# A change to a kernel

A Trainium2 kernel in Tile for eight cores. Each change is traced through the code before it is run; then its result is given, and at the end why.

## The inputs

From the reference program:

~~~python
D_MODEL = 1024
BATCH = 1
SEQ = 512
DEPTH = 2
HEAD_DIM = 64
SC_WIDTH = 512
SC_TAPS = 3
DA_HEADS = 8
DA_WIDTH = DA_HEADS * HEAD_DIM
DA_PAIRS = ((128, 1), (512, 4), (2048, 16))
CC_WIDTH = 512
CC_TAPS = 31
SB_HEADS = 8
SB_WIDTH = SB_HEADS * HEAD_DIM
BLOCK_Q = 128
D_FF = 2816
FFN_TAPS = 3
REL_BUCKETS = 32
REL_MAX_DIST = 2048
EPS = 1e-6
N_EVEN = (DEPTH + 1) // 2
N_ODD = DEPTH // 2
EVEN_IN = 3 * SC_WIDTH + 3 * DA_WIDTH
EVEN_MIX = SC_WIDTH + DA_WIDTH
ODD_IN = 2 * CC_WIDTH + 3 * SB_WIDTH
ODD_MIX = CC_WIDTH + SB_WIDTH
kernel_name = "hybrid_shortconv_dilated_conformer_stickbreak"
_drawn_inputs = setup_float32
def setup_float32(seed: int = 0) -> dict:
    key = jax.random.key(0)
    ks = jax.random.split(key, 20)
    nrm = lambda k, shape, scale: jax.random.normal(k, shape, jnp.float32) * scale
    return {
        "x": nrm(ks[0], (BATCH, SEQ, D_MODEL), 1.0),
        "norm_g": 1.0 + nrm(ks[1], (DEPTH, 4, D_MODEL), 0.05),
        "rel_bias": nrm(ks[2], (REL_BUCKETS, DA_HEADS), 0.5),
        "w_in_even": nrm(ks[3], (N_EVEN, D_MODEL, EVEN_IN), D_MODEL ** -0.5),
        "w_out_even": nrm(ks[4], (N_EVEN, EVEN_MIX, D_MODEL), EVEN_MIX ** -0.5),
        "w_sc": nrm(ks[5], (N_EVEN, SC_TAPS, SC_WIDTH), SC_TAPS ** -0.5),
        "w_in_odd": nrm(ks[6], (N_ODD, D_MODEL, ODD_IN), D_MODEL ** -0.5),
        "w_out_odd": nrm(ks[7], (N_ODD, ODD_MIX, D_MODEL), ODD_MIX ** -0.5),
        "w_cc": nrm(ks[8], (N_ODD, CC_TAPS, CC_WIDTH), CC_TAPS ** -0.5),
        "b_cc": nrm(ks[9], (N_ODD, CC_WIDTH), 0.02),
        "ln_cc_g": 1.0 + nrm(ks[10], (N_ODD, CC_WIDTH), 0.05),
        "ln_cc_b": nrm(ks[11], (N_ODD, CC_WIDTH), 0.02),
        "w_up": nrm(ks[12], (DEPTH, D_MODEL, 2 * D_FF), D_MODEL ** -0.5),
        "w_ffn_conv": nrm(ks[13], (DEPTH, FFN_TAPS, D_FF), FFN_TAPS ** -0.5),
        "b_ffn_conv": nrm(ks[14], (DEPTH, D_FF), 0.02),
        "w_down": nrm(ks[15], (DEPTH, D_FF, D_MODEL), D_FF ** -0.5),
    }
def setup_float32(seed=0):
    import zlib
    import numpy as np
    out = dict(_drawn_inputs(seed))
    spreads = {}
    factors = {'b_cc': 3.66, 'ln_cc_b': 7.483, 'b_ffn_conv': 3.616}
    for name, (base, spread) in spreads.items():
        noise = np.random.default_rng([zlib.crc32(name.encode()), seed]).standard_normal(out[name].shape)
        drawn = base * np.exp(spread * noise) if base else spread * noise
        out[name] = __import__('jax').numpy.asarray(drawn.astype(out[name].dtype))
    for name, factor in factors.items():
        out[name] = (out[name] * factor).astype(out[name].dtype)
    return out
def setup_inputs():
    return {k: jnp.asarray(v).astype(jnp.bfloat16) for k, v in setup_float32(0).items()}
~~~

## The kernel

This version passes the check below. Parts that the changes do not touch are left out, as marked.

~~~python
import math
import ml_dtypes
import numpy as np
import concourse.bass as bass
import concourse.tile as tile
from concourse import masks, mybir
BF = mybir.dt.bfloat16
F32 = mybir.dt.float32
ACT = mybir.ActivationFunctionType
ALU = mybir.AluOpType
AX = mybir.AxisListType
GROUPS = [list(range(8))]
P = 128
S = 512
RW = 64
EPS = 1e-6
NEG = -1e30
WT = (128, 128, 96)
# ... lines 19 to 28 left out
def _bias_table():
    d = 511 - np.arange(640)
    dd = np.maximum(d, 1).astype(np.float32)
    large = 16 + (np.log(dd / np.float32(16)) / np.float32(math.log(128)) * np.float32(16)).astype(np.int32)
    large = np.minimum(large, 31)
    b = np.where(d < 16, d, large)
    cnt = (d <= 128).astype(int) + (d % 4 == 0) + (d % 16 == 0)
    ok = (d >= 0) & (cnt > 0)
    t = np.zeros((34, 640), np.float32)
    for x in range(640):
        if ok[x]:
            t[b[x], x] = 1.0
            hi = np.float32(ml_dtypes.bfloat16(math.log(cnt[x])))
            t[32, x] = hi
            t[33, x] = math.log(cnt[x]) - hi
        else:
            t[32, x] = NEG
    return t.astype(ml_dtypes.bfloat16)
def kernel(tc: tile.TileContext, ins: dict, outs: list) -> None:
    nc = tc.nc
    V, A, G, T, SY = nc.vector, nc.scalar, nc.gpsimd, nc.tensor, nc.sync
    x_in = ins["x"][0]
    out = outs[0][0]
    pid = SY.partition_id()
    def gate(dma, after):
        tc.add_manual_dep(
            dma.ins,
            after.ins.name,
            mybir.DependencyInfo(mybir.DependencyClass.Sync, mybir.DependencyReason.DATA),
            reason="gate",
        )
    with tc.manual_schedule(), tc.sbuf_pool(name="cst", bufs=1) as cst, tc.sbuf_pool(name="wk", bufs=1) as wk, tc.sbuf_pool(
        name="wbig", bufs=4
# ... lines 62 to 274 stand in the diff
        rtile("ev", [P, 8, RW])
        for l in range(2):
            for t in range(3):
                rtile(f"f{l}{t}", [P, 8, RW])
        for b in range(3):
            for q in range(3):
                rtile(f"h{b}{q}", [P, 8, 4 if q == 2 else 2, RW])
        rtile("cc", [RW, 8, RW])
        ydr = cst.tile([P, 8, RW], BF, name="r_yd")
# ... lines 284 to 290 stand in the diff
                cc.wait_inc(semof[n], inc, acquire=[rap(n)])
            def gather(n, src, pat):
                inc = cc.remote_dma_broadcast_einops(rap(n), src, remote_sem=semof[n], repeat=pat)
# ... lines 294 to 305 stand in the diff
            def biasmm(a):
                N = (a + 1) * P
                sps[a] = ps(acc)
                for h in range(2):
                    T.matmul(sps[a][:, :N], lhsT=flip[:], rhs=Wt[:, h, P * (3 - a) :], start=h == 0, stop=False, skip_group_check=True)
# ... lines 311 to 318 stand in the diff
            A.activation(qT[64:128], pT[0][64:128], ACT.Copy, scale=0.125)
            gb = wk.tile([RW, S], F32, name="gb", tag="f", bufs=4)
            A.activation(gb[:], pT[0][0:64], ACT.Copy)
            pt = ps(aux, (RW, 3), BF)
            T.transpose(pt[:], rowsS[:], ident[0:3, 0:3])
            colS = wk.tile([RW, 3], F32, name="colS")
            V.tensor_copy(colS[:], pt[:])
            dsc = cst.tile([RW, 3, RW], BF, name="dsc")
            for t in range(3):
                V.tensor_scalar(out=dsc[:, t], in0=ident[0:64, 0:64], scalar1=colS[:, t : t + 1], scalar2=None, op0=ALU.mult)
            biasmm(3)
            biasmm(2)
            qk(3, False)
            qk(2, False)
# ... lines 333 to 339 stand in the diff
            early_cm.__exit__(None, None, None)
            ysE = wk.tile([P, 8, RW], BF, name="ysE")
            den = wk.tile([P, 4], F32, name="den")
            nmx = wk.tile([P, 4], F32, name="nmx")
            rdn = wk.tile([P, 4], F32, name="rdn")
            prs = {}
            up = wk.tile([RW, 2 + S], BF, name="up")
            for a in QO:
                N = (a + 1) * P
                V.reduce_max(nmx[:, a : a + 1], sps[a][:, :N], axis=AX.X, negate=True)
                prs[a] = wk.tile([P, S], BF, name="pr", bufs=4)
                A.activation(prs[a][:, :N], sps[a][:, :N], ACT.Exp, bias=nmx[:, a : a + 1], accum_out=den[:, a : a + 1])
            A.activation(vT[64:128], pT[2][64:128], ACT.Copy)
            V.memset(up[:, 0:2], 0.0)
            vr = wk.tile([P, 4, RW], BF, name="vr")
            pv = ps(aux, (P, 4, RW), BF)
            oT = ps(aux)
            def pnorm(a):
                N = (a + 1) * P
                V.reciprocal(rdn[:, a : a + 1], den[:, a : a + 1])
                V.tensor_scalar(out=prs[a][:, :N], in0=prs[a][:, :N], scalar1=rdn[:, a : a + 1], scalar2=None, op0=ALU.mult)
            pps, pts = {}, {}
            def ptrans(a, pr):
                pps[a] = ps(acc, (P, 4, P), BF)
                for b in range(a + 1):
                    T.transpose(pps[a][:, b], pr[:, b * P : (b + 1) * P], ident[:])
            def pevac(a, eng):
                pts[a] = wk.tile([P, 4, P], BF, name="pTs", bufs=4)
                if eng is A:
                    A.activation(pts[a][:, : a + 1], pps[a][:, : a + 1], ACT.Copy)
                else:
                    V.tensor_copy(pts[a][:, : a + 1], pps[a][:, : a + 1])
            def pv_mm(a, oT, vr):
                for b in range(a + 1):
                    T.matmul(oT[64:128, a * P : a * P + P], lhsT=vr[:, b], rhs=pts[a][:, b], start=b == 0, stop=b == a, skip_group_check=True)
# ... lines 375 to 378 left out
            for b in range(4):
                T.transpose(pv[:, b], vT[64:128, b * P : (b + 1) * P], ident[64:128, 64:128])
# ... lines 381 to 383 left out
            V.tensor_tensor(up[:, 2:], pT[2][0:64], gc[:], op=ALU.mult)
            V.tensor_copy(vr[:], pv[:])
            pevac(0, V)
            cps = ps(acc)
            for t in range(3):
                T.matmul(cps[0:64, :], lhsT=dsc[:, t], rhs=up[:, t : t + S], start=t == 0, stop=t == 2)
            V.tensor_tensor(ysE[0:64].rearrange("p s f -> p (s f)"), cps[0:64, :], gb[:], op=ALU.mult)
            pv_mm(3, oT, vr)
            for a in (2, 1, 0):
                pv_mm(a, oT, vr)
            A.activation(ysE[64:128].rearrange("p s f -> p (s f)"), oT[64:128, :], ACT.Copy)
# ... lines 395 to 413 stand in the diff
                A.activation(sq[:], xT[:], ACT.Square, accum_out=sx[:])
                xxc["s"] = sx
# ... lines 416 to 424 stand in the diff
                for o, c0, n in ((0, 256, 64), (128, 320, 32)):
                    for h in range(2):
                        eng.tensor_copy(wab[:, :, o + h * n : o + h * n + n], wup[l][:, :, h * 352 + c0 : h * 352 + c0 + n])
# ... lines 428 to 436 stand in the diff
                n = {0: 0, 1: 0}
                tot = sum(len(it) * len(cs) for it, cs in groups) // 2
                for items, cs in groups:
                    for l, w in items:
                        for c in cs:
                            for h in range(2):
                                c0 = h * 512 + c * 256
                                T.matmul(mix[c][h * 64 : h * 64 + 64, 0:256], lhsT=l, rhs=w[:, c0 : c0 + 256], start=n[c] == 0, stop=n[c] == tot - 1, skip_group_check=True)
                            n[c] += 1
                return mix
            def root(sp):
                sdv = wk.tile([P, 1], F32, name="sd", bufs=4)
                A.activation(sdv[:], sp, ACT.Sqrt, bias=epst[:])
                rsv = wk.tile([P, 1], F32, name="rs", bufs=4)
                V.reciprocal(rsv[:], sdv[:])
                return rsv
            CS = (slice(0, 256), slice(256, 512))
            def norm_res(mix, j, b, nxt_act):
                last = b is None
                wz = ps(acc)
                sq = wk.tile([P, S], BF, name="nsq", bufs=1)
                ssv = wk.tile([P, 2], F32, name="ssv", bufs=2)
                st = wk.tile([P, 2, 2], F32, name="st", bufs=2)
                tg = wk.tile([P, S], F32, name="tg", tag="f", bufs=4)
                tx = wk.tile([P, 256], BF, name="tx")
                tgg = wk.tile([P, S], BF, name="tgg")
# ... lines 463 to 471 stand in the diff
                    A.activation(sq[:, CS[c]], tg[:, CS[c]], ACT.Square, accum_out=st[:, 0, c : c + 1])
                A.activation(sq[:, CS[0]], mix[0][:, 0:256], ACT.Square, accum_out=ssv[:, 0:1])
                scale(0)
                if not last:
                    xdot(0)
                A.activation(sq[:, CS[1]], mix[1][:, 0:256], ACT.Square, accum_out=ssv[:, 1:2])
                for c in range(2):
                    T.matmul(sp1[:], lhsT=pair[:], rhs=ssv[:, c : c + 1], start=c == 0, stop=c == 1)
                if not last:
                    tsq(0)
                scale(1)
                if not last:
                    xdot(1)
                rsv = root(sp1[:])
                if last:
                    xf = []
                    for h in range(2):
                        xf.append(late.tile([P, 256], BF, name=f"xf{h}"))
                        V.scalar_tensor_tensor(out=xf[h][:], in0=tg[:, CS[h]], scalar=rsv[:], in1=xT[:, CS[h]], op0=ALU.mult, op1=ALU.add)
                    return xf
                tsq(1)
                warm(wz, 3)
                w1 = wk.tile([P, 6], F32, name="w1", bufs=2)
                xg = wk.tile([P, S], BF, name="xg")
                def newx(c):
                    V.scalar_tensor_tensor(out=xg[:, CS[c]], in0=tgg[:, CS[c]], scalar=rsv[:], in1=xgp[:, CS[c]], op0=ALU.mult, op1=ALU.add)
                V.scalar_tensor_tensor(out=w1[:, 1:3], in0=st[:, 0], scalar=rsv[:], in1=st[:, 1], op0=ALU.mult, op1=ALU.add, accum_out=w1[:, 3:4])
                T.matmul(sp2[:], lhsT=pair[:], rhs=w1[:, 3:4], start=True, stop=True)
                newx(0)
                newx(1)
# ... lines 502 to 555 stand in the diff
                        elif n == "B":
                            for h in range(2):
                                T.matmul(tl[n][h * 64 : h * 64 + 64, 0:256], lhsT=wab[:, k, 128:192], rhs=r[:, h * 4 : h * 4 + 4], **kw)
                        else:
                            c0 = (352 if n[0] == "u" else 0) + int(n[1]) * P
                            T.matmul(tl[n][:], lhsT=w[:, k, c0 : c0 + P], rhs=r, **kw)
                def tap(t, i, sl=slice(0, P)):
                    return colB[sl, t * 6 + l * 3 + i : t * 6 + l * 3 + i + 1]
                def bias(t, sl=slice(0, P)):
                    return colB[sl, 18 + 2 * t + l : 19 + 2 * t + l]
                for ks in KP[:2]:
                    for n in names[:4]:
                        mm(n, ks)
                if l == 0:
                    xx_mm()
                    xx_fin()
                gp = wk.tile([96, 2 + S], BF, name="gp", bufs=1)
                V.memset(gp[:, 0:2], 0.0)
                mm("A", KP[2])
                A.activation(gp[0:64, 2:], tl["A"][0:64], ACT.Copy)
                mm("B", KP[2])
                A.activation(gp[64:96, 2:258], tl["B"][0:32, 0:256], ACT.Copy)
                A.activation(gp[64:96, 258:], tl["B"][64:96, 0:256], ACT.Copy)
                cv2 = late.tile([P, S], F32, name="r", bufs=4)[0:96]
                s96 = slice(0, 96)
# ... lines 581 to 595 left out
                def conv(t):
# ... lines 597 to 601 left out
                    sl = wk.tile([P, S], F32, name="sl", tag="f", bufs=4)
                    A.activation(sl[:], cv[:], ACT.Silu, bias=bias(t))
                    return sl
                def fin_t(t, sl):
                    at = wk.tile([P, 8, RW], BF, name="at", bufs=3)
                    V.tensor_tensor(at[:].rearrange("p s f -> p (s f)"), tl[f"u{t}"][:], sl[:], op=ALU.mult)
                    a2a(f"f{l}{t}", at[:])
                for k in KP:
                    mm("u0", k)
                sl0 = conv(0)
                for k in KP:
                    mm("u1", k)
                s64, s32 = slice(0, 64), slice(64, 96)
                sx = wk.tile([P, S], F32, name="sl", tag="f", bufs=4)
                sy = wk.tile([P, 256], F32, name="sy", tag="f", bufs=4)
                A.activation(sx[64:128], cv2[0:64], ACT.Silu, bias=bias(2, s64))
                sl1 = conv(1)
                A.activation(sy[32:64], cv2[64:96, 0:256], ACT.Silu, bias=bias(2, s32))
                A.activation(sy[96:128], cv2[64:96, 256:], ACT.Silu, bias=bias(2, s32))
                at = wk.tile([P, 8, RW], BF, name="at", bufs=3)
                V.tensor_tensor(at[0:64].rearrange("p s f -> p (s f)"), tl["A"][64:128], sx[64:128], op=ALU.mult)
                preload(ACT.Sqrt)
                fin_t(1, sl1)
                for h in range(2):
                    c = slice(32 + h * 64, 64 + h * 64)
# ... lines 627 to 637 stand in the diff
            for j, pos in ((0, 0), (1, 1), (2, 2), (3, 3), (4, 4)):
                fi.append(lambda j=j, pos=pos: SY.dma_start(out=wio[:, :, pos], in_=wsrc[:, :, j, bass.ds(pid, 1), :].rearrange("p k r c -> p k (r c)")))
            wout1, fw = load_wout(ins["w_out_odd"][0])
            wup[1], fu = load_up(1)
            wdn[1], fd = load_down(1)
            issue(fi + fw[0:1], gf)
            gh = norm_res(mix, 3, 1, ACT.Sigmoid)
            set_xx()
            issue(fw[1:] + fu[0:3], gh)
            G2 = late.tile([P, S + 30], BF, name="G2")
            V.memset(G2[0:64, 0:30], 0.0)
            V.memset(G2[64:128, 0:29], 0.0)
            V.memset(G2[64:128, 541:542], 0.0)
            pO = [ps(acc) for _ in range(2)]
            pV = ps(acc)
# ... lines 653 to 662 stand in the diff
            V.tensor_copy(G2[64:128, 29:541], G2[0:64, 30:542])
            A.activation(qT[64:128], pO[1][0:64], ACT.Copy, scale=0.125)
            A.activation(kT[64:128], pO[1][64:128], ACT.Copy)
            ysC = late.tile([RW, 8, RW], BF, name="ysC")
            ysD = late.tile([P, 8, RW], BF, name="ysD")
            sps = {}
            for a in QO:
                sps[a] = ps(acc)
            cps = ps(acc)
            def conv_cc(i0, i1):
                for i in range(i0, i1):
                    for h in range(2):
                        T.matmul(cps[h * 64 : h * 64 + 64, 0:256], lhsT=dcc[:, i], rhs=G2[:, 2 * i + h * 256 : 2 * i + h * 256 + 256], start=i == 0, stop=i == 15, skip_group_check=True)
# ... lines 676 to 681 left out
            xx_mm()
            mixO = [ps(aux)]
            warm(mixO[0], 6)
# ... lines 685 to 777 left out
            mix = rowproj([(odit, (0,)), (odit, (1,))], mixO)
            gh = norm_res(mix, 5, 2, ACT.Silu)
            issue(fd[4:], gh)
            mix, _ = ffn(1, 2)
            xf = norm_res(mix, 7, None, None)
        fin = wbig.tile([P, 2, 8, 512], BF, tag="big", name="fin")
        with tc.collective(replica_groups=GROUPS, shared_outs=[fin[:, h, :, 0:256] for h in range(2)], sems=2) as c2:
            for h in range(2):
                inc = c2.remote_dma_broadcast_einops(fin[:, h, :, 0:256], xf[h][:], remote_sem=c2.sems[h], repeat="R p f -> S p R f")
                c2.wait_inc(c2.sems[h], inc, acquire=[fin[:, h, :, 0:256]])
# ... lines 788 to 795 left out
~~~

## The check

Each version is built for the chip and then run in the instruction-level simulator with its race detector on. The run must end, and the outputs must be finite and agree with the reference within bounds. A version can fail by a data race, a semaphore race, a deadlock, NaN or inf, wrong values, a read of memory that it has not written, or a refusal by the build. The simulator fills memory that was never written with NaN and refuses most reads of bytes that still belong to an earlier tile. Tile gives a tile its slot at its first write; tiles of one tag take their slots in the order in which the code first writes them, while other ready work may be reordered; a deadlock over slots is found when the kernel is built.

## Change 1, to the kernel above

~~~diff
--- before.py
+++ after.py
@@ -62,213 +62,6 @@
     ) as wbig, tc.psum_pool(name="acc", bufs=6) as acc, tc.psum_pool(name="aux", bufs=2) as aux:
         def ps(pool, shape=(P, S), dt=F32):
             return pool.tile(list(shape), dt, tag="b", name="psb")
-        early_cm = tc.sbuf_pool(name="early", bufs=1)
-        early = early_cm.__enter__()
-        xt = []
-        for i in range(4):
-            t = early.tile([P, 1024], BF, name=f"x{i}")
-            SY.dma_start(out=t[:], in_=x_in[i * P : (i + 1) * P, :])
-            xt.append(t)
-        rb34 = early.tile([34, 1], BF, name="rb34")
-        V.memset(rb34[:], 1.0)
-        zer = cst.tile([P, S], BF, name="zer")
-        V.memset(zer[:], 0.0)
-        epst = cst.tile([P, 1], F32, name="epst")
-        V.memset(epst[:], EPS)
-        scr = cst.tile([P, 1], F32, name="scr")
-        gsc = cst.tile([1, 1], BF, name="gsc")
-        avg = cst.tile([RW, RW], BF, name="avg")
-        V.memset(avg[:], 1.0 / 512)
-        rowsS = early.tile([3, RW], BF, name="rowsS")
-        rowsB = early.tile([P, P], BF, name="rowsB")
-        V.memset(rowsB[:], 0.0)
-        G.dma_start(out=rb34[0:32, :], in_=ins["rel_bias"][:, :])
-        oh = early.tile([34, 640], BF, name="oh")
-        tab = nc.inline_tensor(_bias_table(), name="biastab")
-        G.dma_start(out=oh[:], in_=tab[:])
-        rowsA = early.tile([8, P], BF, name="rowsA")
-        G.dma_start(out=rowsA[:], in_=ins["norm_g"][0, 0].rearrange("(n p) -> n p", p=P))
-        def preload(f):
-            A.activation(scr[:], epst[:], f)
-        preload(ACT.Sqrt)
-        wie = early.tile([P, 8, 3, 2, RW], BF, name="wie")
-        wsrc = ins["w_in_even"][0].rearrange("(k p) (h m r c) -> p k h m r c", p=P, h=2, m=3, r=8)
-        for m in (1, 0, 2):
-            for h in (1, 0):
-                SY.dma_start(out=wie[:, :, m, h, :], in_=wsrc[:, :, h, m, bass.ds(pid, 1), :].rearrange("p k r c -> p k (r c)"))
-        ident = cst.tile([P, P], BF, name="ident")
-        masks.make_identity(nc, ident[:])
-        flip = cst.tile([P, P], BF, name="flip")
-        G.memset(flip[:], 0.0)
-        G.affine_select(out=flip[:], in_=flip[:], compare_op=ALU.not_equal, fill=1.0, base=-127, pattern=[[1, P]], channel_multiplier=1)
-        wf = ins["w_ffn_conv"]
-        bf_ = ins["b_ffn_conv"]
-        wcc = ins["w_cc"][0]
-        rowl = [
-            (rowsS[:], ins["w_sc"][0]),
-            (rowsB[0:6, :], wf[:, :, 0:128].rearrange("l t c -> (l t) c")),
-            (rowsB[6:12, :], wf[:, :, 128:256].rearrange("l t c -> (l t) c")),
-            (rowsB[12:18, 0:96], wf[:, :, 256:352].rearrange("l t c -> (l t) c")),
-            (rowsB[27:42, :].rearrange("i (b c) -> i b c", b=2), wcc[0:30, :].rearrange("(i b) c -> i b c", b=2)),
-            (rowsB[42:43, 0:64], wcc[30:31, :]),
-        ]
-        for t in range(3):
-            rowl.append((rowsB[18 + 2 * t : 20 + 2 * t, 0 : WT[t]], bf_[:, t * 128 : t * 128 + WT[t]]))
-        for h in range(2):
-            rowl.append((rowsB[43:44, h * 64 : h * 64 + 64], ins["b_cc"][:, :]))
-        rowl.append((rowsB[44:52, 0:64], ins["ln_cc_g"][0].rearrange("(r c) -> r c", c=64)))
-        rowl.append((rowsB[52:60, 0:64], ins["ln_cc_b"][0].rearrange("(r c) -> r c", c=64)))
-        for o_, i_ in rowl[:6]:
-            G.dma_start(out=o_, in_=i_)
-        def warm(tl, n):
-            for _ in range(n):
-                T.matmul(tl[:, 0:S], lhsT=zer[:, 0:P], rhs=zer[:], start=True, stop=True, skip_group_check=True)
-        wz = ps(aux)
-        warm(wz, 9)
-        gc0 = early.tile([P, 8], BF, name="gc0")
-        bp = ps(aux, (P, 5))
-        bh = early.tile([P, 10], BF, name="bh")
-        bvh = early.tile([10, P], BF, name="bvh")
-        bdr = nc.dram_tensor("bias_rows", [2, 640], BF, kind="Internal")
-        def bias_mm():
-            for c in range(5):
-                T.matmul(bp[:, c : c + 1], lhsT=oh[:, c * P : c * P + P], rhs=rb34[:], start=True, stop=True)
-        def bias_split():
-            V.tensor_copy(bh[:, 0:5], bp[:])
-            V.tensor_sub(bh[:, 5:10], bp[:], bh[:, 0:5])
-        def bias_row():
-            pt = ps(aux, (P, P), BF)
-            T.transpose(pt[0:10], bh[:], ident[:])
-            pg = ps(acc, (P, 8), BF)
-            T.transpose(pg[:], rowsA[:], ident[0:8, 0:8])
-            return pt, pg
-        def bias_out(pt, pg):
-            V.tensor_copy(bvh[:], pt[0:10])
-            V.tensor_copy(gc0[:], pg[:])
-            SY.dma_start(out=bdr.rearrange("h (c p) -> (h c) p", p=P), in_=bvh[:])
-        hT = early.tile([P, 8, S], BF, name="hT")
-        ss = early.tile([P, 4], F32, name="xss")
-        sd = early.tile([P, 4], F32, name="xsd")
-        rs = early.tile([P, 4], F32, name="xrs")
-        xns, pts = {}, {}
-        def square(i):
-            if i == 1:
-                sq = early.tile([P, 1024], BF, name="xn", bufs=3)
-                V.scalar_tensor_tensor(out=sq[:], in0=xt[i][:], scalar=1.0, in1=xt[i][:], op0=ALU.mult, op1=ALU.mult, accum_out=ss[:, i : i + 1])
-            else:
-                sq = early.tile([P, 1024], BF, name="xsq")
-                A.activation(sq[:], xt[i][:], ACT.Square, accum_out=ss[:, i : i + 1])
-        def root(i):
-            A.activation(sd[:, i : i + 1], ss[:, i : i + 1], ACT.Sqrt, bias=epst[:], scale=1.0 / 1024)
-        def xnorm(i):
-            V.reciprocal(rs[:, i : i + 1], sd[:, i : i + 1])
-            xns[i] = early.tile([P, 1024], BF, name="xn", bufs=3)
-            V.tensor_scalar(out=xns[i][:], in0=xt[i][:], scalar1=rs[:, i : i + 1], scalar2=None, op0=ALU.mult)
-        def xtrans(i):
-            pts[i] = ps(acc, (P, 8, P), BF)
-            for k in range(8):
-                T.transpose(pts[i][:, k], xns[i][:, k * P : (k + 1) * P], ident[:])
-        def fold(m, eng, k0=0, k1=8):
-            w = wie[:, k0:k1, m].rearrange("p k h c -> p k (h c)")
-            eng.tensor_tensor(w, w, gc0[:, k0:k1].unsqueeze(2).to_broadcast([P, k1 - k0, P]), op=ALU.mult)
-        square(0)
-        root(0)
-        square(1)
-        bias_mm()
-        square(2)
-        root(1)
-        root(2)
-        square(3)
-        root(3)
-        xnorm(0)
-        xtrans(0)
-        bias_split()
-        bt = bias_row()
-        warm(wz, 1)
-        xnorm(1)
-        xtrans(1)
-        bias_out(*bt)
-        warm(wz, 1)
-        xnorm(2)
-        xtrans(2)
-        warm(wz, 1)
-        xnorm(3)
-        xtrans(3)
-        warm(wz, 2)
-        V.tensor_copy(hT[:, :, 0:P], pts[0][:])
-        A.activation(hT[:, :, P : 2 * P], pts[1][:], ACT.Copy)
-        fold(1, G)
-        A.activation(hT[:, :, 2 * P : 3 * P], pts[2][:], ACT.Copy)
-        V.tensor_copy(hT[:, :, 3 * P :], pts[3][:])
-        preload(ACT.Exp)
-        fold(0, V)
-        for o_, i_ in rowl[6:]:
-            G.dma_start(out=o_, in_=i_)
-        fold(2, G)
-        xo_b = early.tile([P, S], BF, name="xo_b")
-        for h in range(2):
-            SY.dma_start(out=xo_b[h * 64 : h * 64 + 64, :], in_=x_in[bass.ds(pid * RW, RW), h * 512 : h * 512 + 512])
-        MK = cst.tile([P, S], BF, name="MK")
-        G.memset(MK[:], 0.0)
-        G.affine_select(out=MK[:], in_=MK[:], compare_op=ALU.is_gt, fill=1.0, base=384, pattern=[[-1, S]], channel_multiplier=1)
-        xT = cst.tile([P, S], F32, name="xT")
-        G.tensor_copy(xT[:], xo_b[:])
-        def load_wout(w):
-            t = wbig.tile([P, 8, 1024], BF, tag="big", name="wout")
-            src = w.rearrange("(h r p) n -> h p r n", h=2, p=64)
-            return t, [
-                (lambda h=h, q=q: SY.dma_start(out=t[h * 64 : h * 64 + 64, q * 4 : q * 4 + 4], in_=src[h, :, q * 4 : q * 4 + 4]))
-                for q in range(2)
-                for h in range(2)
-            ]
-        def load_up(l):
-            t = cst.tile([P, 8, 704], BF, name=f"wup{l}")
-            src = ins["w_up"][l].rearrange("(k p) n -> p k n", p=P)
-            return t, [
-                (
-                    lambda h=h, q=q: SY.dma_start(
-                        out=t[:, q * 4 : q * 4 + 4, h * 352 : h * 352 + 352],
-                        in_=src[:, q * 4 : q * 4 + 4, bass.ds(pid * 352 + h * 2816, 352)],
-                    )
-                )
-                for q in range(2)
-                for h in range(2)
-            ]
-        def load_down(l):
-            src = ins["w_down"][l].rearrange("(r c) n -> c r n", c=352)
-            ts, fs = [], []
-            for t in range(3):
-                w = wbig.tile([P, 8, 1024], BF, tag="big", name="wdn")
-                for q in range(4):
-                    fs.append(
-                        lambda w=w, t=t, q=q: SY.dma_start(
-                            out=w[0 : WT[t], q * 2 : q * 2 + 2], in_=src[t * 128 : t * 128 + WT[t], q * 2 : q * 2 + 2]
-                        )
-                    )
-                ts.append(w)
-            return ts, fs
-        def issue(fs, after=None):
-            for i, f in enumerate(fs):
-                d = f()
-                if after is not None:
-                    gate(d, after)
-        def tock():
-            return G.memset(gsc[:], 0.0)
-        wout0, fs = load_wout(ins["w_out_even"][0])
-        issue(fs[0:1])
-        Wt = cst.tile([P, 2, S], BF, name="Wt")
-        for h in range(2):
-            SY.dma_start(out=Wt[:, h], in_=bass.AP(tensor=bdr, offset=h * 640, ap=[[1, P], [1, S]]))
-        issue(fs[1:])
-        gbc = cst.tile([P, 7, S], BF, name="gbc")
-        for h in range(2):
-            SY.dma_start(
-                out=gbc[h * 64 : h * 64 + 64],
-                in_=bass.AP(tensor=ins["norm_g"], offset=1024 + h * 512, ap=[[0, 64], [1024, 7], [1, S]]),
-            )
-        wup = [None, None]
-        wup[0], fs = load_up(0)
-        issue(fs)
         recv = {}
         def rtile(name, shape):
             recv[name] = cst.tile(shape, BF, name="r_" + name)
@@ -284,7 +77,9 @@
         recv["yd"] = ydr
         def rap(n):
             return recv[n][64:128] if n == "yd" else (recv[n][0:96] if n[0] == "f" and n[-1] == "2" else recv[n][:])
-        with tc.collective(replica_groups=GROUPS, shared_outs=[rap(n) for n in recv], sems=len(recv)) as cc:
+        for q in range(3):
+            recv[f"i{q}"] = recv[f"h2{q}"]
+        with tc.collective(replica_groups=GROUPS, shared_outs=[rap(n) for n in recv if n[0] != "i"], sems=len(recv)) as cc:
             semof = {n: cc.sems[i] for i, n in enumerate(recv)}
             def a2a(n, src):
                 inc = cc.remote_dma_broadcast_einops(rap(n), src, remote_sem=semof[n], rearrange="R p S f -> S p R f")
@@ -294,12 +89,208 @@
                 cc.wait_inc(semof[n], inc, acquire=[rap(n)])
             def bcn(ap, n=8):
                 return ap.unsqueeze(1).to_broadcast([ap.shape[0], n, RW])
+            early_cm = tc.sbuf_pool(name="early", bufs=1)
+            early = early_cm.__enter__()
+            xo_b = early.tile([P, S], BF, name="xo_b")
+            for h in range(2):
+                SY.dma_start(out=xo_b[h * 64 : h * 64 + 64, :], in_=x_in[bass.ds(pid * RW, RW), h * 512 : h * 512 + 512])
+            gr = early.tile([16, S], BF, name="gr")
+            A.dma_start(out=gr[:], in_=ins["norm_g"].rearrange("l j (h n) -> (l j h) n", h=2))
+            rb34 = early.tile([34, 1], BF, name="rb34")
+            V.memset(rb34[:], 1.0)
+            zer = cst.tile([P, S], BF, name="zer")
+            V.memset(zer[:], 0.0)
+            epst = cst.tile([P, 1], F32, name="epst")
+            V.memset(epst[:], EPS)
+            scr = cst.tile([P, 1], F32, name="scr")
+            gsc = cst.tile([1, 1], BF, name="gsc")
+            A.dma_start(out=rb34[0:32, :], in_=ins["rel_bias"][:, :])
+            oh = early.tile([34, 640], BF, name="oh")
+            tab = nc.inline_tensor(_bias_table(), name="biastab")
+            A.dma_start(out=oh[:], in_=tab[:])
+            def preload(f):
+                A.activation(scr[:], epst[:], f)
+            preload(ACT.Sqrt)
+            wie = early.tile([P, 8, 3, 2, RW], BF, name="wie")
+            wsrc = ins["w_in_even"][0].rearrange("(k p) (h m r c) -> p k h m r c", p=P, h=2, m=3, r=8)
+            def load_in(m, h):
+                return SY.dma_start(out=wie[:, :, m, h, :], in_=wsrc[:, :, h, m, bass.ds(pid, 1), :].rearrange("p k r c -> p k (r c)"))
+            for m in (1, 0):
+                for h in (1, 0):
+                    load_in(m, h)
+            ident = cst.tile([P, P], BF, name="ident")
+            masks.make_identity(nc, ident[:])
+            selg = early.tile([16, 8, 2, RW], BF, name="selg")
+            G.memset(selg[:], 0.0)
+            G.affine_select(out=selg[:], in_=selg[:], compare_op=ALU.not_equal, fill=1.0, base=0, pattern=[[-2, 8], [-1, 2], [0, RW]], channel_multiplier=1)
+            flip = cst.tile([P, P], BF, name="flip")
+            G.memset(flip[:], 0.0)
+            G.affine_select(out=flip[:], in_=flip[:], compare_op=ALU.not_equal, fill=1.0, base=-127, pattern=[[1, P]], channel_multiplier=1)
+            pair = cst.tile([P, P], F32, name="pair")
+            for a in range(2):
+                for b in range(2):
+                    V.tensor_scalar(out=pair[a * 64 : a * 64 + 64, b * 64 : b * 64 + 64], in0=ident[a * 64 : a * 64 + 64, a * 64 : a * 64 + 64], scalar1=1.0 / 1024, scalar2=None, op0=ALU.mult)
+            avg = cst.tile([RW, RW], BF, name="avg")
+            V.memset(avg[:], 1.0 / 512)
+            rowsS = early.tile([3, RW], BF, name="rowsS")
+            rowsB = early.tile([P, P], BF, name="rowsB")
+            V.memset(rowsB[:], 0.0)
+            def warm(tl, n):
+                for _ in range(n):
+                    T.matmul(tl[:, 0:S], lhsT=zer[:, 0:P], rhs=zer[:], start=True, stop=True, skip_group_check=True)
+            wz = ps(acc)
+            warm(wz, 4)
+            gbc = cst.tile([P, 8, S], BF, name="gbc")
+            def gain(j, eng):
+                pg = ps(aux)
+                T.matmul(pg[:], lhsT=selg[:, j].rearrange("p h r -> p (h r)"), rhs=gr[:], start=True, stop=True)
+                if eng is A:
+                    A.activation(gbc[:, j], pg[:], ACT.Copy)
+                else:
+                    V.tensor_copy(gbc[:, j], pg[:])
+            sx0 = early.tile([P, 1], F32, name="sx0")
+            sq0 = early.tile([P, S], BF, name="sq0")
+            A.activation(sq0[:], xo_b[:], ACT.Square, accum_out=sx0[:])
+            gain(0, V)
+            xg0 = early.tile([P, S], BF, name="xg0")
+            V.tensor_tensor(xg0[:], xo_b[:], gbc[:, 0], op=ALU.mult)
+            xxc = {}
+            xxc["p"] = spx = ps(acc, (P, 1))
+            T.matmul(spx[:], lhsT=pair[:], rhs=sx0[:], start=True, stop=True)
+            sd0 = early.tile([P, 2], F32, name="sd0")
+            A.activation(sd0[:, 0:1], spx[:], ACT.Sqrt, bias=epst[:])
+            V.reciprocal(sd0[:, 1:2], sd0[:, 0:1])
+            warm(wz, 2)
+            def send(b, src, rs):
+                hh = wk.tile([P, S], BF, name="hh")
+                hs = wk.tile([P, 4, 2, RW], BF, name="hs", bufs=1)
+                pth = []
+                for q in range(3):
+                    j0, j1 = q, (q + 1 if q < 2 else 4)
+                    c = slice(j0 * P, j1 * P)
+                    V.tensor_scalar(out=hh[:, c], in0=src[:, c], scalar1=rs, scalar2=None, op0=ALU.mult)
+                    pt = ps(acc, (P, j1 - j0, P), BF)
+                    pth.append(pt)
+                    for j2 in range(j0, j1):
+                        T.transpose(pt[:, j2 - j0], hh[:, j2 * P : j2 * P + P], ident[:])
+                for q in range(3):
+                    j0, j1 = q, (q + 1 if q < 2 else 4)
+                    dst = hs[:, j0:j1].rearrange("p j h f -> p (j h f)")
+                    sc = pth[q][:].rearrange("p a f -> p (a f)")
+                    if q == 1:
+                        A.activation(dst, sc, ACT.Copy)
+                    else:
+                        V.tensor_copy(dst, sc)
+                    gather(f"{b}{q}", hs[:, j0:j1].rearrange("p j h f -> p (j h) f"), "R p k f -> S p R k f")
+                return tock()
+            def tock():
+                return G.memset(gsc[:], 0.0)
+            gi = send("i", xg0, sd0[:, 1:2])
+            bp = ps(aux, (P, 5))
+            bh = early.tile([P, 10], BF, name="bh")
+            bvh = early.tile([10, P], BF, name="bvh")
+            bdr = nc.dram_tensor("bias_rows", [2, 640], BF, kind="Internal")
+            for c in range(5):
+                T.matmul(bp[:, c : c + 1], lhsT=oh[:, c * P : c * P + P], rhs=rb34[:], start=True, stop=True)
+            V.tensor_copy(bh[:, 0:5], bp[:])
+            V.tensor_sub(bh[:, 5:10], bp[:], bh[:, 0:5])
+            pt = ps(aux, (P, P), BF)
+            T.transpose(pt[0:10], bh[:], ident[:])
+            V.tensor_copy(bvh[:], pt[0:10])
+            SY.dma_start(out=bdr.rearrange("h (c p) -> (h c) p", p=P), in_=bvh[:])
+            xT = cst.tile([P, S], F32, name="xT")
+            V.tensor_copy(xT[:], xo_b[:])
+            def xx_fin():
+                xxc["b"] = wk.tile([P, 1], F32, name="xxb", bufs=2)
+                V.tensor_scalar(out=xxc["b"][:], in0=xxc["p"][:], scalar1=EPS, scalar2=None, op0=ALU.add)
+            xx_fin()
+            for j in range(1, 8):
+                gain(j, A if j % 2 else V)
+            preload(ACT.Exp)
+            wf = ins["w_ffn_conv"]
+            bf_ = ins["b_ffn_conv"]
+            wcc = ins["w_cc"][0]
+            rowl = [
+                (rowsS[:], ins["w_sc"][0]),
+                (rowsB[0:6, :], wf[:, :, 0:128].rearrange("l t c -> (l t) c")),
+                (rowsB[6:12, :], wf[:, :, 128:256].rearrange("l t c -> (l t) c")),
+                (rowsB[12:18, 0:96], wf[:, :, 256:352].rearrange("l t c -> (l t) c")),
+                (rowsB[27:42, :].rearrange("i (b c) -> i b c", b=2), wcc[0:30, :].rearrange("(i b) c -> i b c", b=2)),
+                (rowsB[42:43, 0:64], wcc[30:31, :]),
+            ]
+            for t in range(3):
+                rowl.append((rowsB[18 + 2 * t : 20 + 2 * t, 0 : WT[t]], bf_[:, t * 128 : t * 128 + WT[t]]))
+            for h in range(2):
+                rowl.append((rowsB[43:44, h * 64 : h * 64 + 64], ins["b_cc"][:, :]))
+            rowl.append((rowsB[44:52, 0:64], ins["ln_cc_g"][0].rearrange("(r c) -> r c", c=64)))
+            rowl.append((rowsB[52:60, 0:64], ins["ln_cc_b"][0].rearrange("(r c) -> r c", c=64)))
+            for o_, i_ in rowl:
+                G.dma_start(out=o_, in_=i_)
+            MK = cst.tile([P, S], BF, name="MK")
+            G.memset(MK[:], 0.0)
+            G.affine_select(out=MK[:], in_=MK[:], compare_op=ALU.is_gt, fill=1.0, base=384, pattern=[[-1, S]], channel_multiplier=1)
+            def load_wout(w):
+                t = wbig.tile([P, 8, 1024], BF, tag="big", name="wout")
+                src = w.rearrange("(h r p) n -> h p r n", h=2, p=64)
+                return t, [
+                    (lambda h=h, q=q: SY.dma_start(out=t[h * 64 : h * 64 + 64, q * 4 : q * 4 + 4], in_=src[h, :, q * 4 : q * 4 + 4]))
+                    for q in range(2)
+                    for h in range(2)
+                ]
+            def load_up(l):
+                t = cst.tile([P, 8, 704], BF, name=f"wup{l}")
+                src = ins["w_up"][l].rearrange("(k p) n -> p k n", p=P)
+                return t, [
+                    (
+                        lambda h=h, q=q: SY.dma_start(
+                            out=t[:, q * 4 : q * 4 + 4, h * 352 : h * 352 + 352],
+                            in_=src[:, q * 4 : q * 4 + 4, bass.ds(pid * 352 + h * 2816, 352)],
+                        )
+                    )
+                    for q in range(2)
+                    for h in range(2)
+                ]
+            def load_down(l):
+                src = ins["w_down"][l].rearrange("(r c) n -> c r n", c=352)
+                ts, fs = [], []
+                for t in range(3):
+                    w = wbig.tile([P, 8, 1024], BF, tag="big", name="wdn")
+                    for q in range(4):
+                        fs.append(
+                            lambda w=w, t=t, q=q: SY.dma_start(
+                                out=w[0 : WT[t], q * 2 : q * 2 + 2], in_=src[t * 128 : t * 128 + WT[t], q * 2 : q * 2 + 2]
+                            )
+                        )
+                    ts.append(w)
+                return ts, fs
+            def issue(fs, after=None):
+                for i, f in enumerate(fs):
+                    d = f()
+                    if after is not None:
+                        gate(d, after)
+            for h in (1, 0):
+                gate(load_in(2, h), gi)
+            Wt = cst.tile([P, 2, S], BF, name="Wt")
+            for h in range(2):
+                gate(SY.dma_start(out=Wt[:, h], in_=bass.AP(tensor=bdr, offset=h * 640, ap=[[1, P], [1, S]])), gi)
+            wout0, fs = load_wout(ins["w_out_even"][0])
+            issue(fs, gi)
+            wup = [None, None]
+            wup[0], fu0 = load_up(0)
+            issue(fu0[0:1], gi)
+            def hrhs(b, k):
+                h, j = k // 4, k % 4
+                q = min(j, 2)
+                return recv[f"{b}{q}"][:, :, (j - q) * 2 + h, :]
+            KP = ((0, 4), (1, 5), (2, 6, 3, 7))
             QO = (3, 2, 1, 0)
             pT = [ps(acc) for _ in range(3)]
             sps = {}
-            def inproj(m):
-                for k in range(8):
-                    T.matmul(pT[m][:], lhsT=wie[:, k, m].rearrange("p h c -> p (h c)"), rhs=hT[:, k, :], start=k == 0, stop=k == 7, skip_group_check=True)
+            def inproj(ms):
+                for ks in KP:
+                    for m in ms:
+                        for k in ks:
+                            T.matmul(pT[m][:], lhsT=wie[:, k, m].rearrange("p h c -> p (h c)"), rhs=hrhs("i", k), start=k == 0, stop=k == 7, skip_group_check=True)
             qT = wk.tile([P, S], BF, name="qT")
             kT = wk.tile([P, S], BF, name="kT")
             vT = wk.tile([P, S], BF, name="vT")
@@ -311,8 +302,7 @@
             def qk(a, start):
                 N = (a + 1) * P
                 T.matmul(sps[a][:, :N], lhsT=qT[64:128, a * P : (a + 1) * P], rhs=kT[64:128, :N], start=start, stop=True, skip_group_check=True)
-            inproj(1)
-            inproj(0)
+            inproj((1, 0))
             V.tensor_copy(kT[64:128], pT[1][64:128])
             gc = wk.tile([RW, S], F32, name="gc", tag="f", bufs=4)
             A.activation(gc[:], pT[1][0:64], ACT.Copy)
@@ -333,7 +323,7 @@
             for a in (1, 0):
                 biasmm(a)
                 qk(a, False)
-            inproj(2)
+            inproj((2,))
             colB = cst.tile([P, 64], F32, name="colB")
             pt = ps(aux, (P, P), BF)
             T.transpose(pt[:], rowsB[:], ident[:])
@@ -395,19 +385,14 @@
             a2a("ev", ysE[:])
             ge = tock()
             V.tensor_copy(colB[:], pt[:, 0:64])
-            pair = cst.tile([P, P], F32, name="pair")
-            for a in range(2):
-                for b in range(2):
-                    G.tensor_scalar(out=pair[a * 64 : a * 64 + 64, b * 64 : b * 64 + 64], in0=ident[a * 64 : a * 64 + 64, a * 64 : a * 64 + 64], scalar1=1.0 / 1024, scalar2=None, op0=ALU.mult)
             late_cm = tc.sbuf_pool(name="late", bufs=1, reuse_waits="tile")
             late = late_cm.__enter__()
             wdn = [None, None]
             wdn[0], fd = load_down(0)
-            issue(fd[0:4], ge)
+            issue(fu0[1:] + fd[0:2], ge)
             xgp = cst.tile([P, S], BF, name="xgp")
             def set_xg(j):
-                G.tensor_tensor(xgp[:], xT[:], gbc[:, j], op=ALU.mult)
-            xxc = {}
+                G.tensor_tensor(xgp[:], xT[:], gbc[:, j + 1], op=ALU.mult)
             def set_xx():
                 sq = wk.tile([P, S], BF, name="nsq", bufs=1)
                 sx = wk.tile([P, 1], F32, name="sx", bufs=2)
@@ -416,9 +401,6 @@
             def xx_mm():
                 xxc["p"] = sp = ps(aux, (P, 1))
                 T.matmul(sp[:], lhsT=pair[:], rhs=xxc["s"][:], start=True, stop=True)
-            def xx_fin():
-                xxc["b"] = wk.tile([P, 1], F32, name="xxb", bufs=2)
-                V.tensor_scalar(out=xxc["b"][:], in0=xxc["p"][:], scalar1=EPS, scalar2=None, op0=ALU.add)
             set_xg(1)
             wab = cst.tile([P, 8, 192], BF, name="wab")
             def pack(l, eng):
@@ -428,9 +410,6 @@
             pack(0, V)
             mixE = [ps(aux) for _ in range(2)]
             warm(mixE[0], 4)
-            set_xx()
-            xx_mm()
-            xx_fin()
             preload(ACT.Sqrt)
             warm(mixE[0], 2)
             def rowproj(groups, mix):
@@ -463,9 +442,9 @@
                 sp1 = ps(acc, (P, 1))
                 sp2 = ps(acc, (P, 1))
                 def scale(c):
-                    V.tensor_tensor(tg[:, CS[c]], mix[c][:, 0:256], gbc[:, j - 1, CS[c]], op=ALU.mult)
+                    V.tensor_tensor(tg[:, CS[c]], mix[c][:, 0:256], gbc[:, j, CS[c]], op=ALU.mult)
                     if not last:
-                        G.tensor_tensor(tgg[:, CS[c]], tg[:, CS[c]], gbc[:, j, CS[c]], op=ALU.mult)
+                        G.tensor_tensor(tgg[:, CS[c]], tg[:, CS[c]], gbc[:, j + 1, CS[c]], op=ALU.mult)
                 def xdot(c):
                     V.scalar_tensor_tensor(out=tx[:], in0=tg[:, CS[c]], scalar=2.0, in1=xT[:, CS[c]], op0=ALU.mult, op1=ALU.mult, accum_out=st[:, 1, c : c + 1])
                 def tsq(c):
@@ -502,54 +481,29 @@
                 A.activation(w1[:, 4:5], sp2[:], ACT.Sqrt, bias=xxc["b"][:], scale=rsv[:])
                 V.reciprocal(w1[:, 5:6], w1[:, 4:5])
                 warm(wz, 3)
-                hh = wk.tile([P, S], BF, name="hh")
-                hs = wk.tile([P, 4, 2, RW], BF, name="hs", bufs=1)
-                pth = []
-                for q in range(3):
-                    j0, j1 = q, (q + 1 if q < 2 else 4)
-                    c = slice(j0 * P, j1 * P)
-                    V.tensor_scalar(out=hh[:, c], in0=xg[:, c], scalar1=w1[:, 5:6], scalar2=None, op0=ALU.mult)
-                    pt = ps(acc, (P, j1 - j0, P), BF)
-                    pth.append(pt)
-                    for j2 in range(j0, j1):
-                        T.transpose(pt[:, j2 - j0], hh[:, j2 * P : j2 * P + P], ident[:])
-                for q in range(3):
-                    j0, j1 = q, (q + 1 if q < 2 else 4)
-                    dst = hs[:, j0:j1].rearrange("p j h f -> p (j h f)")
-                    src = pth[q][:].rearrange("p a f -> p (a f)")
-                    if q == 1:
-                        A.activation(dst, src, ACT.Copy)
-                    else:
-                        V.tensor_copy(dst, src)
-                    gather(f"h{b}{q}", hs[:, j0:j1].rearrange("p j h f -> p (j h) f"), "R p k f -> S p R k f")
-                gt = tock()
+                gt = send(f"h{b}", xg, w1[:, 5:6])
                 V.scalar_tensor_tensor(out=xT[:], in0=tg[:], scalar=rsv[:], in1=xT[:], op0=ALU.mult, op1=ALU.add)
                 warm(wz, 9)
                 preload(nxt_act)
                 if j < 5:
                     set_xg(j + 2)
                 return gt
-            def hrhs(b, k):
-                h, j = k // 4, k % 4
-                q = min(j, 2)
-                return recv[f"h{b}{q}"][:, :, (j - q) * 2 + h, :]
-            KP = ((0, 4), (1, 5), (2, 6, 3, 7))
             evit = [(recv["ev"][:, r], wout0[:, r]) for r in range(8)]
             mix = rowproj([(evit, (0,)), (evit, (1,))], mixE)
             gh = norm_res(mix, 1, 0, ACT.Silu)
             set_xx()
-            issue(fd[4:], gh)
+            issue(fd[2:10], gh)
             dcc = cst.tile([P, 16, RW], BF, name="dcc")
             for h in range(2):
                 sl = slice(h * 64, h * 64 + 64)
                 G.tensor_tensor(dcc[sl], ident[sl, sl].unsqueeze(1).to_broadcast([64, 16, RW]), colB[sl, 27:43].unsqueeze(2).to_broadcast([64, 16, RW]), op=ALU.mult)
-            def ffn(l, b):
+            def ffn(l, b, rest=()):
                 w = wup[l]
                 names = ("A", "B", "g0", "g1", "u0", "u1")
                 tl = {n: ps(acc) for n in names}
                 def mm(n, ks):
                     for k in ks:
-                        r = hrhs(b, k)
+                        r = hrhs(f"h{b}", k)
                         kw = dict(start=k == 0, stop=k == 7, skip_group_check=True)
                         if n == "A":
                             T.matmul(tl[n][:], lhsT=wab[:, k, 0:128], rhs=r, **kw)
@@ -627,11 +581,12 @@
                     V.tensor_tensor(at[64:96, h * 4 : h * 4 + 4].rearrange("p s f -> p (s f)"), tl["B"][c, 0:256], sy[c], op=ALU.mult)
                 a2a(f"f{l}2", at[0:96])
                 gx = tock()
+                issue(rest, gx)
                 wd = wdn[l]
                 its = [[(recv[f"f{l}{t}"][0 : WT[t], r], wd[t][0 : WT[t], r]) for r in range(8)] for t in range(3)]
                 mix = rowproj([(its[0], (0, 1)), (its[1], (0, 1)), (its[2], (0,)), (its[2], (1,))], [ps(aux) for _ in range(2)])
                 return mix, gx
-            mix, gf = ffn(0, 0)
+            mix, gf = ffn(0, 0, fd[10:])
             wio = late.tile([P, 8, 5, RW], BF, name="wio")
             wsrc = ins["w_in_odd"][0].rearrange("(k p) (j r c) -> p k j r c", p=P, j=5, r=8)
             fi = []
@@ -653,10 +608,10 @@
             for ks in KP:
                 for m in range(2):
                     for k in ks:
-                        T.matmul(pO[m][:], lhsT=wio[:, k, 2 * m : 2 * m + 2].rearrange("p h c -> p (h c)"), rhs=hrhs(1, k), start=k == 0, stop=k == 7, skip_group_check=True)
+                        T.matmul(pO[m][:], lhsT=wio[:, k, 2 * m : 2 * m + 2].rearrange("p h c -> p (h c)"), rhs=hrhs("h1", k), start=k == 0, stop=k == 7, skip_group_check=True)
                 for k in ks:
                     for h in range(2):
-                        T.matmul(pV[h * 64 : h * 64 + 64, 0:256], lhsT=wio[:, k, 4], rhs=hrhs(1, k)[:, h * 4 : h * 4 + 4], start=k == 0, stop=k == 7, skip_group_check=True)
+                        T.matmul(pV[h * 64 : h * 64 + 64, 0:256], lhsT=wio[:, k, 4], rhs=hrhs("h1", k)[:, h * 4 : h * 4 + 4], start=k == 0, stop=k == 7, skip_group_check=True)
             sg = late.tile([RW, S], F32, name="sg", bufs=1)
             A.activation(sg[:], pO[0][64:128], ACT.Sigmoid)
             V.tensor_tensor(G2[0:64, 30:542], pO[0][0:64], sg[:], op=ALU.mult)
~~~

### Trace

1. Hunks in order.
 - The old prologue goes: full-sequence load of `xt`, `hT`, weight fold, DMA of `gbc`.
 - `recv["i0..2"]` become aliases of `recv["h20..2"]`; `sems=len(recv)` grows by 3; `shared_outs` skips names starting with "i".
 - A new prologue sits inside the collective: `xo_b`, `gr`, `selg`, `pair`, `gbc` [P,8,S], `spx`, `send`, bias rows, `rowl`, gated loads. `hrhs` and `KP` move up, and `inproj(ms)` reads `hrhs("i", k)`.
 - `pair`, the first `set_xx`/`xx_mm`/`xx_fin` and the old `hh`/`hs` code leave their old places.
 - `gbc` indices rise by one.
 - The `fd`/`fu0` issue points move, and `ffn` gains `rest`.

2. Names and semaphores. `recv` holds ev, six f, nine h, cc and yd, which is 18; with i0 to i2 it is 21. `semof = {n: cc.sems[i] for i, n in enumerate(recv)}` enumerates all 21, so i2 and h22 get different semaphores although they share bytes. No other key begins with "i", so `shared_outs` names each buffer once. `rap("i2")` falls to `recv[n][:]`. Can an h2 increment meet an i wait? No: each semaphore carries one exchange.

3. Aliased bytes. Can a fast core's h2 broadcast land in a slow core's buffer while the slow core still reads i?
 - The last i reads are `inproj((2,))` on TensorE. On core Y, `up` reads `pT[2]`, `cps` reads `up`, `ysE[0:64]` reads `cps`, and `a2a("ev", ysE[:])` sends it.
 - MATMULs complete in program order (the Trainium skill, "TensorE: Matmul & The Clock Gate"), and `up` needs the k=7 matmul, the last in `KP`. So Y's ev goes out after all of Y's i reads.
 - Core X reads ev from all eight ranks in `evit`, then runs `norm_res(mix, 1, 0, ...)`, and its h2 gather in `norm_res(mix, 5, 2, ...)` depends on that chain by data. Every pair of cores is covered, because ev is an all-to-all.
 - Z's older i write into Y is also before: Y reads only after its i wait for all ranks.
 
 The order is a happens-before chain, not luck of timing.

4. Does the first i exchange deadlock? The send needs `xo_b` (first on SY), `gr` (ACT queue), `ident`, `selg`, `pair` and `epst`. None of these waits on a remote value or on `gi`. SY then has four `wie` loads and the `bdr` store, whose source depends on `oh`, `rb34` and PE work behind the send's transposes. Only after that come the loads gated on `gi`. Even if the i waits stand ahead of `tock` on its queue, every peer sends without needing anything gated, so the wait ends.

5. Layout. `xo_b` has partition h*64+row and columns of half h. Transposing block j2 gives [feature f, (h, row)], stored as `hs[f, j, h, row]`. Feature index is h*512+j*128+f, so k=h*4+j. First trip k=0: q=0, index 0. Middle k=5: h=1, j=1, q=1, index 1. Last k=7: h=1, j=3, q=2, index (3-2)*2+1=3, the last of four. Rank-major tokens make rhs [P, 8, 64], 512 columns, matching out [P, 512]. `start` falls on k=0 and `stop` on k=7, first and last in `KP`. `wie` uses `(k p)`, the same feature order.

6. Gains. Row of `gr` is (l*4+j)*2+h, 16 rows. `selg` is 1 where partition - 2j - h = 0, so `gain(j)` puts row 2j+h on partitions h*64..h*64+63. Old `gbc[j]` was norm row j+1 (offset 1024); new `gbc[j]` is row j. `scale` went from j-1 to j and j to j+1, and `set_xg` from j to j+1: the same rows. For the last call j=7, `gbc[:, 7]` exists, and the j+1 access is under `if not last`. All eight are written before step-1's later readers: `gain(0, V)`, then `range(1, 8)`.

7. Statistics. `pair` has 1/1024 at both same-row positions, so `spx` is the mean square over both halves, and `sd0` is sqrt(spx+EPS) and its reciprocal. `pair` on V takes in0 and out on partitions a*64, with `ident` written earlier. `xx_fin()` stores spx+EPS in `xxc["b"]`; `xT` is still a copy of `xo_b` at the first `norm_res`, so the removed `set_xx` would have given the same number. The old folded gain is now in `xg0`.

8. PSUM slots. acc: wz, spx, three transposes, pT[1] make 6. pT[0] takes wz, whose last `warm` is earlier. sps[3], sps[2], sps[1] and sps[0] together take the three transposes, already evacuated, and spx after `xx_fin`; pT[2] takes pT[1], read by the `kT` and `gc` copies. No later-in-program release is needed. aux: gain(0), bp, pt, then gains 1 to 7, each read right after it is written, so two slots suffice. Removing the early `xx_mm` frees one aux tile next to `mixE`. GpSimd touches none of these banks.

9. Late binding. `load_in` closes over `wsrc`, which is rebound for w_in_odd later; could a load use the wrong source? Its last call is `gate(load_in(2, h), gi)`, before that rebinding. `send` calls `tock`, defined below it but before the first call.

10. Weight loads. `fd` has 12 entries: 0-3 tile 0, 4-7 tile 1, 8-11 tile 2. Issued: [0:2] on ge, [2:10] on gh, [10:] on gx, all 12 once. `issue(rest, gx)` stands before the `rowproj` that reads `wd[2]`. `fu0[0:1]` is issued on gi and `fu0[1:]` on ge, ahead of `pack(0, V)`, which reads all of `wup[0]`. Does V blocking in `pack` make a cycle? ge needs the ev exchange, whose producers are ahead of `pack` on V on every core, so no. gx needs only the f sends, which do not use `wdn`. First-write order of tag "big" remains wout0, three wdn, then wout1.

11. `rest` argument order: `ffn(0, 0, fd[10:])` is evaluated before `fd` is rebound by `load_down(1)`. Fine.

12. Legality and initial bytes. `rb34` is memset whole and then DMAed on ACT; `rowsB` is memset before the `rowl` loads. The ACT-queue DMAs do no cast. `selg` is memset before `affine_select`, on 16 partitions with three free dims. `hh` and `hs` gain an earlier use, under the same tags. Space: cst grows by 1 KiB through `gbc`; early loses `xt`, `hT`, `xn` and `xsq`, about 24 KiB or more, and gains about 6. The late total cannot be formed.

13. early lifetime. Readers of `wie`, `rowsB`, `gr` and `selg` all precede `early_cm.__exit__`; `late` uses `reuse_waits="tile"`.

14. Weighing. No fault followed. The riskiest access is the h2 broadcast onto bytes that served i, closed by `a2a("ev", ysE[:])`, which every core reaches only after its i reads. What remains is whether the builder or the race detector accepts a shared out written twice, on which the Trainium skill does not say. The forecast is a pass.

Verdict before the run: it passes the check (chance of passing: 80 in 100).

### Result

The version passed the check.

## Why change 1 passed

A near version read memory that it had not written, or went out of bounds:

~~~text
concourse.bass_interp.WorkerFailure: Worker process crashed during simulation: 1 (exit code 1), 2 (exit code 1), 3 (exit code 1), 4 (exit code 1), 5 (exit code 1), 6 (exit code 1), 7 (exit code 1), 8 (exit code 1)
Worker 1 raised RuntimeError: Attempt to read data for sbuf tensor wdn_444 (id: 79) accessed memory that's uninitialized
(The other workers' errors are in this exception's `raised`, and on stderr.)
~~~

From that version to this one:

~~~diff
--- before.py
+++ after.py
@@ -498,5 +498,5 @@
                 sl = slice(h * 64, h * 64 + 64)
                 G.tensor_tensor(dcc[sl], ident[sl, sl].unsqueeze(1).to_broadcast([64, 16, RW]), colB[sl, 27:43].unsqueeze(2).to_broadcast([64, 16, RW]), op=ALU.mult)
-            def ffn(l, b):
+            def ffn(l, b, rest=()):
                 w = wup[l]
                 names = ("A", "B", "g0", "g1", "u0", "u1")
@@ -582,10 +582,10 @@
                 a2a(f"f{l}2", at[0:96])
                 gx = tock()
+                issue(rest, gx)
                 wd = wdn[l]
                 its = [[(recv[f"f{l}{t}"][0 : WT[t], r], wd[t][0 : WT[t], r]) for r in range(8)] for t in range(3)]
                 mix = rowproj([(its[0], (0, 1)), (its[1], (0, 1)), (its[2], (0,)), (its[2], (1,))], [ps(aux) for _ in range(2)])
                 return mix, gx
-            mix, gf = ffn(0, 0)
-            issue(fd[10:], gf)
+            mix, gf = ffn(0, 0, fd[10:])
             wio = late.tile([P, 8, 5, RW], BF, name="wio")
             wsrc = ins["w_in_odd"][0].rearrange("(k p) (j r c) -> p k j r c", p=P, j=5, r=8)
~~~

The near version broke in the split load of the down weights. `load_down` yields 12 closures, four per tile. The change issues `fd[0:2]` on `ge`, `fd[2:10]` on `gh` and passes `fd[10:]` to `ffn`. The last two closures are t=2 with q=2 and q=3, so they fill `w[0:96, 4:6]` and `w[0:96, 6:8]` of the third tile. Inside `ffn`, the `its[2]` groups read `wd[2][0:96, r]` for r from 0 to 7.

`issue(rest, gx)` stands ahead of that `rowproj`, so the writes precede the reads in the code and the reads get a dependency on them.

The near version ran `issue(fd[10:], gf)` after `ffn` returned. Its gate was the same, since `gf` is the returned `gx`; only the place differed. The matmuls for r=4 to 7 were then written before any DMA had filled those slices, so nothing held them. Its message names `wdn_444` as uninitialized, likely the third tile at r=4. The rule comes from the code order and the message: a read is ordered only behind writes already written in the code, and a matmul's read of never-written bytes is refused.

The aliased `i` and `h2` buffers hold through the `ev` chain.

On a chip. No chip run of this version is shown, and a pass in the simulator leaves that open.

The trace in hindsight. The forecast was right. Step 10 decided it: it counted 12 closures, each issued once, and placed `issue(rest, gx)` before the `rowproj` that reads `wd[2]`.

False in step 10: "ge needs the ev exchange". `ge` is a Pool memset written after this core's `a2a`, and `wait_inc` there only declares a count and holds no engine.

Also false in step 10: `pack(0, V)` does not read "all of `wup[0]`". It reads columns 256:352 and 608:704, which is 192 of 704, over all eight k, so it still depends on all four loaded pieces.

False in step 12: "gains about 6". `gr`, `selg`, `sq0` and `xg0` take 1+2+1+1 = 5 KiB, plus 12 bytes for `sx0` and `sd0`, before padding.

The pass settles, for the checker, step 14's doubt about a buffer written by two exchanges, and the late space total step 12 could not form. No step's verdict rested on left-out lines.

To carry over. When a weight load is split into pieces issued at several places in Tile, list each piece's slice and check that its issue stands in the code before the first read of that slice, since a gate on the DMA does not make an earlier-written read wait.
